# Weight-slot allocation and overlap of the output projection, feed-forward and store phases in the last stage of a DiT block

A Trainium2 kernel in raw Bass for eight cores, reviewed for correctness before it was run.

## The reference

~~~python
import math
import jax, jax.numpy as jnp
from jax import lax
import numpy as np
D_MODEL = 2048
BATCH = 8
SEQ = 2048
DEPTH = 1
GRID_W = 64
CTX_LEN = 256
HEAD_DIM = 128
N_HEADS = 8
N_KV_HEADS = 2
Q_PER_KV = N_HEADS // N_KV_HEADS
ATTN_W = N_HEADS * HEAD_DIM
KV_W = N_KV_HEADS * HEAD_DIM
POOL_WINDOWS = (2, 4, 8, 16)
N_POOL_GROUPS = len(POOL_WINDOWS)
POOL_W = D_MODEL // 2
POOL_GROUP_W = POOL_W // N_POOL_GROUPS
MIX_W = POOL_W + ATTN_W
PROJ_W = POOL_W + ATTN_W + 2 * KV_W
D_FF = ((8 * D_MODEL // 3 + 255) // 256) * 256
ROPE_THETA = 10000.0
AXIS_ROT = HEAD_DIM // 2
Q_BLOCK = 128
EPS = 1e-6
N_MOD = 6
kernel_name = "hybrid_pool_gqa_dit_block"
def _rmsnorm(x, g):
    xf = x.astype(jnp.float32)
    y = xf * lax.rsqrt(jnp.mean(xf * xf, axis=-1, keepdims=True) + EPS)
    return (y * g.astype(jnp.float32)).astype(x.dtype)
def _split_proj(p):
    pool = p[..., :POOL_W]
    q = p[..., POOL_W:POOL_W + ATTN_W]
    k = p[..., POOL_W + ATTN_W:POOL_W + ATTN_W + KV_W]
    v = p[..., POOL_W + ATTN_W + KV_W:]
    return pool, q, k, v
def _heads_q(q):
    B, T, _ = q.shape
    return q.reshape(B, T, N_KV_HEADS, Q_PER_KV, HEAD_DIM)
def _heads_kv(k):
    B, T, _ = k.shape
    return k.reshape(B, T, N_KV_HEADS, HEAD_DIM)
def _axial_angles(T):
    n_rows = T // GRID_W
    rows = jnp.repeat(jnp.arange(n_rows, dtype=jnp.float32), GRID_W)
    cols = jnp.tile(jnp.arange(GRID_W, dtype=jnp.float32), n_rows)
    freqs = ROPE_THETA ** (-jnp.arange(0, AXIS_ROT, 2, dtype=jnp.float32) / AXIS_ROT)
    ang = jnp.concatenate([rows[:, None] * freqs, cols[:, None] * freqs], axis=-1)
    return jnp.cos(ang), jnp.sin(ang)
def _rope_2d(x, cos, sin):
    extra = x.ndim - 3
    cos = cos.reshape(cos.shape[0], *([1] * extra), cos.shape[-1])
    sin = sin.reshape(sin.shape[0], *([1] * extra), sin.shape[-1])
    xf = x.astype(jnp.float32).reshape(*x.shape[:-1], HEAD_DIM // 2, 2)
    x1, x2 = xf[..., 0], xf[..., 1]
    out = jnp.stack([x1 * cos - x2 * sin, x1 * sin + x2 * cos], axis=-1)
    return out.reshape(x.shape).astype(x.dtype)
def _attend(q, k, v):
    B, T = q.shape[0], q.shape[1]
    nb = T // Q_BLOCK
    scale = 1.0 / math.sqrt(HEAD_DIM)
    qb = q.reshape(B, nb, Q_BLOCK, N_KV_HEADS, Q_PER_KV, HEAD_DIM).transpose(1, 0, 2, 3, 4, 5)
    def one_block(q_blk):
        s = jnp.einsum('bqkgd,bskd->bkgqs', q_blk, k,
                       preferred_element_type=jnp.float32) * scale
        p = jax.nn.softmax(s, axis=-1).astype(v.dtype)
        return jnp.einsum('bkgqs,bskd->bqkgd', p, v)
    o = lax.map(one_block, qb)
    return o.transpose(1, 0, 2, 3, 4, 5).reshape(B, T, ATTN_W)
def _pool_mixer(u, w_grp, scale):
    B, T, _ = u.shape
    uf = u.astype(jnp.float32).reshape(B, T, N_POOL_GROUPS, POOL_GROUP_W)
    cs = jnp.concatenate([jnp.zeros_like(uf[:, :1]), jnp.cumsum(uf, axis=1)], axis=1)
    t = jnp.arange(T)[:, None]
    half = jnp.array(POOL_WINDOWS, dtype=jnp.int32)[None, :] // 2
    lo = jnp.clip(t - half, 0, T)
    hi = jnp.clip(t + half, 0, T)
    gi = jnp.arange(N_POOL_GROUPS)[None, :]
    win_mean = (cs[:, hi, gi] - cs[:, lo, gi]) / (hi - lo).astype(jnp.float32)[None, :, :, None]
    pooled = (win_mean - uf).astype(u.dtype)
    mixed = jnp.einsum('btgc,gcd->btgd', pooled, w_grp).reshape(B, T, POOL_W)
    return mixed * scale
def _swiglu(h, w_gate, w_up, w_down):
    return (jax.nn.silu(h @ w_gate) * (h @ w_up)) @ w_down
def setup_inputs(seed: int = 0) -> dict:
    key = jax.random.key(seed)
    ks = jax.random.split(key, 18)
    f32 = jnp.float32
    def nrm(k, shape, fan_in, mult=1.0):
        return jax.random.normal(k, shape, f32) * (mult * fan_in ** -0.5)
    return {
        "x": jax.random.normal(ks[0], (BATCH, SEQ, D_MODEL), f32),
        "c": jax.random.normal(ks[1], (BATCH, D_MODEL), f32),
        "ctx": jax.random.normal(ks[2], (BATCH, CTX_LEN, D_MODEL), f32),
        "c_ctx": jax.random.normal(ks[3], (D_MODEL,), f32),
        "w_ada": nrm(ks[4], (DEPTH, D_MODEL, N_MOD * D_MODEL), D_MODEL, 0.5),
        "b_ada": 0.02 * jax.random.normal(ks[5], (DEPTH, N_MOD * D_MODEL), f32),
        "norm_mix": 1.0 + 0.05 * jax.random.normal(ks[6], (DEPTH, D_MODEL), f32),
        "norm_ffn": 1.0 + 0.05 * jax.random.normal(ks[7], (DEPTH, D_MODEL), f32),
        "w_in": nrm(ks[8], (DEPTH, D_MODEL, PROJ_W), D_MODEL),
        "pool_w": nrm(ks[9], (DEPTH, N_POOL_GROUPS, POOL_GROUP_W, POOL_GROUP_W), POOL_GROUP_W),
        "pool_scale": 1.0 + 0.1 * jax.random.normal(ks[10], (DEPTH, POOL_W), f32),
        "q_norm": 1.0 + 0.05 * jax.random.normal(ks[11], (DEPTH, HEAD_DIM), f32),
        "k_norm": 1.0 + 0.05 * jax.random.normal(ks[12], (DEPTH, HEAD_DIM), f32),
        "w_out": nrm(ks[13], (DEPTH, MIX_W, D_MODEL), MIX_W),
        "w_gate": nrm(ks[14], (DEPTH, D_MODEL, D_FF), D_MODEL),
        "w_up": nrm(ks[15], (DEPTH, D_MODEL, D_FF), D_MODEL),
        "w_down": nrm(ks[16], (DEPTH, D_FF, D_MODEL), D_FF),
        "final_norm": 1.0 + 0.05 * jax.random.normal(ks[17], (D_MODEL,), f32),
    }
def reference(x, c, ctx, c_ctx, w_ada, b_ada, norm_mix, norm_ffn, w_in, pool_w,
              pool_scale, q_norm, k_norm, w_out, w_gate, w_up, w_down, final_norm):
    T = x.shape[1]
    cos, sin = _axial_angles(T)
    for layer in range(DEPTH):
        mod_lat = jax.nn.silu(c) @ w_ada[layer] + b_ada[layer]
        mod_ctx = jax.nn.silu(c_ctx) @ w_ada[layer] + b_ada[layer]
        sh_m, sc_m, g_m, sh_f, sc_f, g_f = jnp.split(mod_lat, N_MOD, axis=-1)
        csh_m, csc_m, cg_m, csh_f, csc_f, cg_f = jnp.split(mod_ctx, N_MOD, axis=-1)
        last = layer == DEPTH - 1
        hc = _rmsnorm(ctx, norm_mix[layer]) * (1.0 + csc_m) + csh_m
        if last:
            kv_c = hc @ w_in[layer][:, POOL_W + ATTN_W:]
            k_c, v_c = kv_c[..., :KV_W], kv_c[..., KV_W:]
        else:
            p_c, q_c, k_c, v_c = _split_proj(hc @ w_in[layer])
        k_c = _rmsnorm(_heads_kv(k_c), k_norm[layer])
        v_c = _heads_kv(v_c)
        hx = _rmsnorm(x, norm_mix[layer]) * (1.0 + sc_m[:, None]) + sh_m[:, None]
        p_x, q_x, k_x, v_x = _split_proj(hx @ w_in[layer])
        q_x = _rope_2d(_rmsnorm(_heads_q(q_x), q_norm[layer]), cos, sin)
        k_x = _rope_2d(_rmsnorm(_heads_kv(k_x), k_norm[layer]), cos, sin)
        k_all = jnp.concatenate([k_c, k_x], axis=1)
        v_all = jnp.concatenate([v_c, _heads_kv(v_x)], axis=1)
        attn_x = _attend(q_x, k_all, v_all)
        pool_x = _pool_mixer(p_x, pool_w[layer], pool_scale[layer])
        mix_x = jnp.concatenate([pool_x, attn_x], axis=-1) @ w_out[layer]
        if not last:
            q_c = _rmsnorm(_heads_q(q_c), q_norm[layer])
            attn_c = _attend(q_c, k_c, v_c)
            pool_c = _pool_mixer(p_c, pool_w[layer], pool_scale[layer])
            ctx = ctx + cg_m * (jnp.concatenate([pool_c, attn_c], axis=-1) @ w_out[layer])
            hfc = _rmsnorm(ctx, norm_ffn[layer]) * (1.0 + csc_f) + csh_f
            ctx = ctx + cg_f * _swiglu(hfc, w_gate[layer], w_up[layer], w_down[layer])
        x = x + g_m[:, None] * mix_x
        hf = _rmsnorm(x, norm_ffn[layer]) * (1.0 + sc_f[:, None]) + sh_f[:, None]
        x = x + g_f[:, None] * _swiglu(hf, w_gate[layer], w_up[layer], w_down[layer])
    return _rmsnorm(x, final_norm)
~~~

## The kernel before

This version passed the check below.

Parts that the change does not touch are left out, as marked.

~~~python
import contextlib
import math
import numpy as np
import concourse.bass as bass
import concourse.mybir as mybir
from concourse.bass_utils import run_bass_kernel_spmd
F32 = mybir.dt.float32
BF16 = mybir.dt.bfloat16
AF = mybir.ActivationFunctionType
ALU = mybir.AluOpType
AX = mybir.AxisListType
T = 2048
D = 2048
CTX = 256
DFF = 5632
NF = 44
EPS = 1e-6
POOL_WINDOWS = (2, 4, 8, 16)
ENGS = ("pe", "act", "dve", "pool", "sp")
GRAIN = 256
class Sched:
    def __init__(self):
# ... lines 23 to 27 left out
    @staticmethod
    def _flat(keys):
        out = []
        for k in keys:
# ... lines 32 to 56 left out
    def _emit_waits(self, eng, toks, skip_self):
        for k in sorted(toks):
# ... lines 59 to 63 left out
            self.seen[eng][k] = v
            self.prog[eng].append(("wait", k, v))
    def _record(self, tok, reads, writes):
        k, v = tok
# ... lines 68 to 74 left out
    def op(self, eng, fns, reads=(), writes=()):
# ... lines 76 to 78 left out
        toks = self._collect(eng, reads, writes)
        self._emit_waits(eng, toks, skip_self=(eng == "pe"))
        self.cnt[eng] = self.cnt.get(eng, 0) + 1
        tok = (eng, self.cnt[eng])
        self.prog[eng].append(("op", fns, eng, 1))
        self._record(tok, reads, writes)
        return tok
    def dma(self, queue, out, in_, group, reads=(), writes=(), slow=False):
        reads, writes = self._flat(reads), self._flat(writes)
        toks = self._collect(queue, reads, writes)
# ... lines 89 to 95 left out
        return tok
    def final_wait(self, eng, groups):
        toks = {g: self.cnt[g] for g in groups if self.cnt.get(g, 0) > 0}
        self._emit_waits(eng, toks, skip_self=False)
    def generate(self, nc):
        keys = [k for k, v in self.cnt.items() if v > 0]
        with contextlib.ExitStack() as st:
            sems = {k: st.enter_context(nc.semaphore("s_" + str(k))) for k in keys}
# ... lines 104 to 121 left out
class Buf:
    def __init__(self, arena, width, off, shape, dt):
        self.off, self.shape = off, list(shape)
        self.esz = 4 if dt == F32 else 2
# ... lines 126 to 155 left out
def build_program():
    nc = bass.Bass("TRN2", target_bir_lowering=False)
    def din(name, shape):
        return nc.dram_tensor(name, list(shape), F32, kind="ExternalInput").ap()
# ... lines 160 to 166 left out
    gqk_d = din("gqk", [2, 128])
    fn_d = din("fn", [D])
    win_d = din("win", [5, 128, 16, 512])
    pw_d = din("pw", [128, 4, 2, 256])
    wo_d = din("wo", [8, 128, 4096])
    wgu_d = din("wgu", [NF, 128, 4096])
    wd_d = din("wd", [16, 128, 11 * 512])
    cmat_d = din("cmat", [128, 21, 128])
    rope_d = din("rope", [128, 2, 16, 64])
    pfix_d = din("pfix", [128, 4, 2, 8])
    crow_d = din("crow", [D])
    grow_d = nc.dram_tensor("grow", [2, 128, 16], F32, kind="Internal").ap()
    out_d = nc.dram_tensor("out", [T, D], F32, kind="ExternalOutput").ap()
    s = Sched()
    with contextlib.ExitStack() as st:
        ARENA_W = 53200
        arena = st.enter_context(nc.sbuf_tensor("arena", [128, ARENA_W], F32))
        P = [st.enter_context(nc.psum_tensor("ps%d" % i, [128, 1024], F32)) for i in range(4)]
        def buf(off, shape, dt):
            return Buf(arena, ARENA_W, off, shape, dt)
        def bank(b):
            return P[b // 2][:, (b % 2) * 512:(b % 2) * 512 + 512]
        def bank_bf(b, n):
            return bank(b).bitcast(BF16)[:, 0:n * 128].rearrange("p (a b) -> p a b", a=n)
        def ps(b):
            return ("ps", b)
        O_QT, O_CP, O_GB, O_SM, O_OV = 0, 32768, 65536, 90112, 93696
        QT = buf(O_QT, [128, 8, T], BF16)
        CP = buf(O_CP, [128, 8, T], BF16)
        GB = buf(O_GB, [128, 3, D], F32)
        small = {"o": O_SM}
        def sm(shape, dt):
            b = buf(small["o"], shape, dt)
            small["o"] += b.nb
            assert small["o"] <= O_OV
            return b.ap
        ident = sm([128, 128], BF16)
# ... lines 204 to 217 left out
        def cat(j):
            return (CP, j) if j < 8 else (QT, j - 8)
        def cat_ap(j, c0, c1):
            b_, jj = cat(j)
            return b_.ap[:, jj, c0:c1]
        def cat_k(j, c0, c1):
            b_, jj = cat(j)
            return b_.k(jj, (c0, c1))
        HX = [buf(O_OV + g * 16384, [128, 16, 512], BF16) for g in range(4)]
        U = [buf(O_OV + 65536 + i * 16384, [128, 16, 512], BF16) for i in range(2)]
        kT = buf(O_OV + 98304, [128, 2, T + CTX], BF16)
        V = buf(O_OV + 107520, [128, 18, 2, 130], BF16)
        gS = buf(O_OV + 116992, [128, 2, 128], F32)
        assert V.end <= gS.off and gS.end <= ARENA_W * 4
        wring = [buf(O_CP + i * 16384, [128, 16, 512], BF16) for i in range(2)]
        xt = [buf(O_QT + i * 8192, [128, D], F32) for i in range(2)] + [buf(O_GB + 8192 + i * 8192, [128, D], F32) for i in range(2)]
        ashift = [buf(kT.off, [128, 16, 512], BF16), buf(O_QT + 16384, [128, 16, 512], BF16)]
        xn = [buf(O_QT + 16384 + i * 4096, [128, D], BF16) for i in range(4)] + [buf(U[1].off + i * 4096, [128, D], BF16) for i in range(4)]
        hxc = buf(O_QT, [128, 16, 256], BF16)
        o = O_GB
        rope = buf(o, [128, 2, 16, 64], F32); o += 8192
        junk = buf(o, [128, 512], F32); o += 2048
        qn = [buf(o + i * 2048, [128, 512], F32) for i in range(2)]; o += 4096
        t1 = buf(o, [128, 512], F32); o += 2048
        t2 = buf(o, [128, 512], F32); o += 2048
        qr = [buf(o + i * 1024, [128, 512], BF16) for i in range(2)]; o += 2048
        tabs = [buf(o + i * 1024, [128, 2, 128], F32) for i in range(4)]; o += 4096
        assert o <= O_SM
        wt = [buf(HX[0].off + i * 8192, [128, D], F32) for i in range(3)]
        crow = buf(HX[0].off + 24576, [128, D], F32)
        o = HX[2].off
        bands = buf(o, [128, 20, 128], BF16); o += 5120
        poolw = buf(o, [128, 4, 2, 256], BF16); o += 4096
        assert o <= HX[2].end
        o = HX[3].off
        pooled = [buf(o + i * 2048, [128, 2, 512], BF16) for i in range(2)]; o += 4096
        E = [buf(o + i * 2048, [128, 1024], BF16) for i in range(4)]; o += 8192
        osb = [buf(o + i * 1024, [128, 512], BF16) for i in range(2)]; o += 2048
        assert o <= HX[3].end
        x1 = buf(O_OV, [128, 8, D], F32)
        o = x1.end
        ring = [buf(o + i * 11264, [128, 5632], BF16) for i in range(2)]; o += 22528
        sg = [buf(o + i * 2048, [128, 512], F32) for i in range(2)]; o += 4096
        tmp3 = [buf(o + i * 2048, [128, 512], F32) for i in range(2)]; o += 4096
        actT = buf(o, [128, 11, 1024], BF16)
        xn3 = [buf(o + 4096 + i * 4096, [128, D], BF16) for i in range(4)]; o += 22528
        assert o <= ARENA_W * 4, o
        s.dma("sp", cc, cc_d, "g_cc", writes=["cc"])
        s.dma("sp", bcol, bcol_d, "g_sm0", writes=["bcol"])
        s.dma("sp", vecs, vecs_d, "g_sm1", writes=["vecs"])
        s.dma("pool", ident, cmat_d[:, 0, :], "g_id", writes=["ident"])
        s.op("act", lambda e: e.activation(out=sc2[:, :, 0], in_=cc[:, 0, :], func=AF.Silu), reads=["cc"], writes=["sc2a"])
        s.op("act", lambda e: e.activation(out=sc2[:, :, 1], in_=cc[:, 1, :], func=AF.Silu), reads=["cc"], writes=["sc2b"])
        def wada_mods(ch, slot, b):
            part = ch // 4
            base = part * 16 + (ch % 4) * 4
            modps = bank(b)[:, 0:128].rearrange("p (a b) -> p a b", b=2)
            def piece(blk):
                s.op("pe", [lambda e, kc=kc: e.matmul(modps[:, base + blk, :], lhsT=slot.ap[:, kc, blk * 128:(blk + 1) * 128], rhs=sc2[:, kc, :],
                                                      start=(kc == 0), stop=(kc == 15)) for kc in range(16)],
                     reads=[slot.k(), "sc2a", "sc2b"], writes=[ps(b)])
                if blk == 3:
                    s.op("dve", lambda e: e.tensor_tensor(out=modsb[:, base:base + 4, :], in0=modps[:, base:base + 4, :],
                                                          in1=bcol[:, base:base + 4].unsqueeze(2).to_broadcast([128, 4, 2]), op=ALU.add),
                         reads=[ps(b), "bcol"], writes=["mod%d" % part, ("mod", ch)])
            return [lambda blk=blk: piece(blk) for blk in range(4)]
        def win_load(n, sl, after=()):
            s.dma("pool", wring[sl].ap, win_d[n], "g_w%d" % sl, reads=after, writes=[wring[sl].k()])
        def wada_load(ch, dst, group, after=()):
            s.dma("pool", dst.ap, wada_d[ch], group, reads=after, writes=[dst.k()])
        def row_src(k):
            return x_d[k * 128:(k + 1) * 128, :] if k < 16 else ctx_d[(k - 16) * 128:(k - 15) * 128, :]
        def xt_of(k):
# ... lines 291 to 293 left out
        def x_load(k, after=()):
            t_ = xt_of(k)
            s.dma("pool", t_.ap, row_src(k), "g_x%d" % xt.index(t_), reads=after, writes=[t_.k()])
        def x_rows(k):
            t_, n_ = xt_of(k), xn_of(k)
            sl = k % 4
            ss, rs = xst[:, sl:sl + 1], xst[:, 4 + sl:5 + sl]
            s.op("act", lambda e: e.activation(out=n_.ap, in_=t_.ap, func=AF.Square, accum_out=ss), reads=[t_.k()], writes=[n_.k(), ("ss", sl)])
            s.op("act", lambda e: e.activation(out=ss, in_=ss, func=AF.Sqrt, scale=1.0 / D, bias=EPS), reads=[("ss", sl)], writes=[("ss", sl)])
            s.op("dve", lambda e: e.reciprocal(out=rs, in_=ss), reads=[("ss", sl)], writes=[("rs", sl)])
            s.op("dve", lambda e: e.tensor_scalar(out=n_.ap, in0=t_.ap, scalar1=rs, scalar2=None, op0=ALU.mult), reads=[t_.k(), ("rs", sl)], writes=[n_.k(), ("row", k)])
        tcnt = {"i": 0}
        def x_turn(g, jp):
            nt = 4 if g < 4 else 2
            b = 4 + tcnt["i"] % 3
            W = nt * 128
            for half in range(2):
                j = 2 * jp + half
                dst = bank(b).bitcast(BF16)[:, half * 512:half * 512 + W]
                s.op("pe", [lambda e, q_=q_, j=j, dst=dst: e.transpose(out=dst[:, q_ * 128:(q_ + 1) * 128], in_=xn_of(4 * g + q_).ap[:, j * 128:(j + 1) * 128], identity=ident)
                            for q_ in range(nt)],
                     reads=[xn_of(4 * g + q_).k((j * 128, (j + 1) * 128)) for q_ in range(nt)] + ["ident"], writes=[ps(b)])
            src = bank(b).bitcast(BF16).rearrange("p (a t) -> p a t", a=2)[:, :, 0:W]
            j2 = (2 * jp, 2 * jp + 2)
            if g < 4:
                dst, dk = HX[g].ap[:, j2[0]:j2[1], :], HX[g].k(j2)
            else:
                dst, dk = hxc.ap[:, j2[0]:j2[1], :], hxc.k(j2)
            if tcnt["i"] % 2 == 0:
                s.op("dve", lambda e: e.tensor_copy(out=dst, in_=src), reads=[ps(b)], writes=[dk])
            else:
                s.op("act", lambda e: e.activation(out=dst, in_=src, func=AF.Copy), reads=[ps(b)], writes=[dk])
            tcnt["i"] += 1
        def scale_win(slot, kcs):
            for kc in kcs:
                s.op("dve", lambda e, kc=kc: e.tensor_scalar(out=slot.ap[:, kc, :], in0=slot.ap[:, kc, :], scalar1=ABv[:, 0, kc:kc + 1], scalar2=None, op0=ALU.mult),
                     reads=[slot.k(kc), ("AB0", kc // 4)], writes=[slot.k(kc)])
        def modulate(g):
            a = 0 if g < 4 else 1
            for j in range(16):
                h_ = HX[g] if g < 4 else hxc
                v, vk = h_.ap[:, j, :], h_.k(j)
                s.op("dve", lambda e, j=j, v=v: e.tensor_scalar(out=v, in0=v, scalar1=ABv[:, a, j:j + 1], scalar2=modsb[:, j, a:a + 1], op0=ALU.mult, op1=ALU.add),
                     reads=[vk, ("AB%d" % a, j // 4), ("mod", j // 4)], writes=[vk])
        def inproj(slot, t, b, kcs=range(16), ctx=False):
            src, t = (hxc, t) if ctx else (HX[t // 4], t % 4)
            s.op("pe", [lambda e, kc=kc: e.matmul(bank(b), lhsT=src.ap[:, kc, t * 128:(t + 1) * 128], rhs=slot.ap[:, kc, :], start=(kc == 0), stop=(kc == 15)) for kc in kcs],
                 reads=[slot.k((kcs[0], kcs[-1] + 1)), src.k((kcs[0], kcs[-1] + 1), (t * 128, (t + 1) * 128))], writes=[ps(b)])
        def u_out(n, t, b):
            u_ = U[n]
            if t % 2:
                s.op("dve", lambda e: e.tensor_copy(out=u_.ap[:, t, :], in_=bank(b)), reads=[ps(b)], writes=[u_.k(t)])
            else:
                s.op("act", lambda e: e.activation(out=u_.ap[:, t, :], in_=bank(b), func=AF.Copy), reads=[ps(b)], writes=[u_.k(t)])
        ascale = [wring[1], HX[2], HX[3], ashift[0]]
        for k in range(4):
            x_load(k)
        wada_load(4, ascale[0], "g_a0")
        s.dma("sp", gqk[:, 0, :], gqk_d[0].partition_broadcast(128), "g_sm0", writes=["gq"])
        s.dma("sp", gqk[:, 1, :], gqk_d[1].partition_broadcast(128), "g_sm1", writes=["gk"])
        s.dma("sp", pfix, pfix_d, "g_pfix", writes=["pfix"])
        for k in range(4):
            x_rows(k)
            x_load(k + 4)
        win_load(0, 0)
        for c in range(1, 4):
            wada_load(4 + c, ascale[c], "g_a%d" % c)
        for jp in range(8):
            x_turn(0, jp)
        for k in range(4, 8):
            x_rows(k)
            x_load(k + 4)
        KT = 7
# ... lines 367 to 474 left out
        def st_square(n):
            kind, t, wn = items[n]
            b = (n + 4) % 6
            W = nh_of(n) * 128
# ... lines 479 to 497 left out
        def st_rope(n, part):
            kind, t, wn = items[n]
            nh = nh_of(n)
            W = nh * 128
# ... lines 502 to 555 left out
        def pool_pieces(idx):
# ... lines 557 to 559 left out
            Ug = U[g // 2]
            def window(kc, b):
                c0 = (g % 2) * 256 + kc * 128
                fns, rk = [], []
# ... lines 564 to 576 left out
                if i in (0, 3):
                    lo, e_ = (0, 0) if i == 0 else (504, 1)
                    s.op("dve", lambda e: e.tensor_tensor(out=pl.ap[:, kc, lo:lo + 8], in0=bank(b)[:, lo:lo + 8], in1=pfix[:, g, e_, :], op=ALU.mult),
                         reads=[ps(b), "pfix"], writes=[pl.k(kc)])
            def mix(dc, b):
                c = g * 2 + dc
                s.op("pe", [lambda e, kc=kc: e.matmul(bank(b), lhsT=poolw.ap[:, g, kc, dc * 128:(dc + 1) * 128], rhs=pl.ap[:, kc, :], start=(kc == 0), stop=(kc == 1)) for kc in range(2)],
                     reads=[poolw.k(g), pl.k()], writes=[ps(b)])
                s.op("dve", lambda e: e.tensor_scalar(out=CP.ap[:, c, i * 512:(i + 1) * 512], in0=bank(b), scalar1=vecs[:, 32 + c:33 + c], scalar2=None, op0=ALU.mult),
                     reads=[ps(b), "vecs"], writes=[CP.k(c, (i * 512, (i + 1) * 512))])
            return [lambda: window(0, 6), lambda: window(1, 6), lambda: mix(0, 6), lambda: mix(1, 6)]
        units = [(i, h) for i in range(4) for h in range(8)]
        steps = [(u, pr) for u in range(32) for pr in range(9)]
        ot = P[2][:].rearrange("p (a c) -> p a c", a=2)
        def emit_qk(si):
            u, pr = steps[si]
            i, h = units[u]
            pp = si % 2
            s.op("pe", [lambda e, c=c: e.matmul(P[pp][:, c * 512:(c + 1) * 512], lhsT=kT.ap[:, h // 4, (2 * pr + c) * 128:(2 * pr + c + 1) * 128],
                                                rhs=QT.ap[:, h, i * 512:(i + 1) * 512], start=True, stop=True) for c in range(2)],
                 reads=[kT.k(h // 4, (2 * pr * 128, (2 * pr + 2) * 128)), QT.k(h, (i * 512, (i + 1) * 512))], writes=[ps(2 * pp), ps(2 * pp + 1)])
            s.op("act", lambda e: e.activation(out=E[si % 4].ap, in_=P[pp][:], func=AF.Exp), reads=[ps(2 * pp), ps(2 * pp + 1)], writes=[E[si % 4].k()])
        def emit_pv(si):
# ... lines 600 to 604 left out
            for c in range(2):
                ch = 2 * pr + c
                for qb in range(4):
                    fns.append(lambda e, c=c, ch=ch, qb=qb: e.matmul(bank(4 + qb // 2)[:, (qb % 2) * 129:(qb % 2) * 129 + 129],
                                                                     lhsT=Eb.ap[:, c * 512 + qb * 128:c * 512 + (qb + 1) * 128], rhs=V.ap[:, ch, g, 0:129],
                                                                     start=(ch == 0 and qb % 2 == 0), stop=(ch == 17), skip_group_check=True))
            s.op("pe", fns, reads=[Eb.k(), V.k((2 * pr, 2 * pr + 2))], writes=[ps(4), ps(5)])
            if pr == 8:
                r_, ob = rD[u % 2], osb[u % 2]
                s.op("dve", lambda e: e.reciprocal(out=r_.rearrange("p (a b) -> p a b", a=2), in_=ot[:, :, 128:258:129]), reads=[ps(4), ps(5)], writes=[("rD", u % 2)])
                s.op("dve", lambda e: e.tensor_tensor(out=ob.ap.rearrange("p (a b c) -> p a b c", a=2, b=2), in0=ot[:, :, 0:258].rearrange("p a (b c) -> p a b c", b=2)[:, :, :, 0:128],
                                                      in1=r_.rearrange("p (a b) -> p a b", a=2).unsqueeze(3).to_broadcast([128, 2, 2, 128]), op=ALU.mult),
                     reads=[ps(4), ps(5), ("rD", u % 2)], writes=[ob.k()])
        def emit_ot(u):
            i, h = units[u]
            ob = osb[u % 2]
            pT = bank_bf(7, 4)
            s.op("pe", [lambda e, qb=qb: e.transpose(out=pT[:, qb, :], in_=ob.ap[:, qb * 128:(qb + 1) * 128], identity=ident) for qb in range(4)],
                 reads=[ob.k(), "ident"], writes=[ps(7)])
            s.op("dve", lambda e: e.tensor_copy(out=QT.ap[:, h, i * 512:(i + 1) * 512], in_=bank(7).bitcast(BF16)[:, 0:512]), reads=[ps(7)], writes=[QT.k(h, (i * 512, (i + 1) * 512))])
        fill = {}
        for u in range(0, 32, 2):
            for at, f in zip((1, 6, 10, 15), pool_pieces(u // 2)):
                fill[u * 9 + at] = f
        at_si = {"i": -1}
        wn = {"i": 0}
        def attention_step():
            si = at_si["i"]
            at_si["i"] += 1
            if si + 1 < len(steps):
                emit_qk(si + 1)
            if si in fill:
                fill[si]()
            if si >= 1:
                emit_pv(si - 1)
            if si >= 9 and si < len(steps) and steps[si][1] == 4:
                emit_ot(steps[si][0] - 1)
            if 0 <= si < len(steps) and steps[si][1] in ((2, 4, 7) if steps[si][0] % 2 else (2, 4)) and wn["i"] < 64:
                wt_sum(wn["i"])
                wn["i"] += 1
        NI = len(items)
        for n in range(NI + 4):
            def has(m):
                return 0 <= m < NI
            if has(n):
# ... lines 650 to 652 left out
                if n == NI - 7:
                    s.dma("sp", crow.ap, crow_d.partition_broadcast(128), "g_sm0", writes=[crow.k()])
                    for blk in range(3):
                        wt_load(blk)
                if n == NI - 1:
                    s.op("act", lambda e: e.activation(out=crow.ap, in_=crow.ap, func=AF.Silu), reads=[crow.k()], writes=[crow.k()])
                if n == NI - 3:
                    s.dma("pool", poolw.ap, pw_d, "g_pw", writes=[poolw.k()])
                    s.dma("pool", bands.ap, cmat_d[:, 1:21, :], "g_bands", writes=[bands.k()])
            if has(n - 1):
                st_square(n - 1)
            if has(n - 4):
                st_out(n - 4)
            if has(n - 2):
                st_rope(n - 2, 0)
            if has(n - 1):
                st_reduce(n - 1)
            if has(n - 2):
                st_rope(n - 2, 1)
            if has(n - 1):
                st_scale(n - 1)
            if has(n - 2):
                st_rope(n - 2, 2)
            if has(n - 3):
                st_turn(n - 3)
            if n >= NI:
                attention_step()
        while at_si["i"] <= len(steps):
            attention_step()
        emit_ot(31)
        s.dma("sp", GB.ap[:, 2, :], fn_d.partition_broadcast(128), "g_sm0", writes=[GB.k(2)])
        s.op("dve", lambda e: e.scalar_tensor_tensor(out=ABv[:, 2, :], in0=modf[:, 32:48], scalar=1.0, in1=vecs[:, 16:32], op0=ALU.add, op1=ALU.mult),
             reads=[("mfp", 2), "vecs"], writes=["AB2"])
        items3 = []
        for p in range(2):
            items3 += [("wo", k) for k in range(8)]
            for q in range(4):
                items3 += [("wgu", 11 * q + f) for f in range(11)] + [("wd", 4 * q + n) for n in range(4)]
        r3 = {"next": 0, "cons": 0}
        def ring3_load():
            i = r3["next"]
            if i >= len(items3):
                return
            kind, k = items3[i]
            src = {"wo": wo_d, "wgu": wgu_d, "wd": wd_d}[kind][k]
            W = 5632 if kind == "wd" else 4096
            s.dma("pool", ring[i % 2].ap[:, 0:W], src, "g_r3_%d" % (i % 2), writes=[ring[i % 2].k((0, W))])
            r3["next"] += 1
        def ring3_take():
            i = r3["cons"]
            r3["cons"] += 1
            return ring[i % 2]
        ssp = stat[:, 16:48].rearrange("p (a b) -> p a b", a=8)
        tcount = {"i": 0}
        def evac_residual(b, t, n, gidx, squares):
            tb, jb = tmp3[tcount["i"] % 2], sg[tcount["i"] % 2]
            tcount["i"] += 1
            cr = (n * 512, (n + 1) * 512)
            xs = x1.ap[:, t, cr[0]:cr[1]]
            s.op("dve", lambda e: e.tensor_tensor(out=tb.ap, in0=bank(b), in1=GB.ap[:, gidx, cr[0]:cr[1]], op=ALU.mult), reads=[ps(b), GB.k(gidx, cr)], writes=[tb.k()])
            s.op("dve", lambda e: e.tensor_tensor(out=xs, in0=tb.ap, in1=xs, op=ALU.add), reads=[tb.k(), x1.k(t, cr)], writes=[x1.k(t, cr)])
            if squares:
                s.op("act", lambda e: e.activation(out=jb.ap, in_=xs, func=AF.Square, accum_out=ssp[:, t, n:n + 1]), reads=[x1.k(t, cr)], writes=[jb.k(), ("ssp", t, n)])
        def rstd_of(t):
            ss, rs = stat[:, 48 + t:49 + t], stat[:, 56 + t:57 + t]
            s.op("dve", lambda e: e.tensor_reduce(out=ss, in_=ssp[:, t, :], axis=AX.X, op=ALU.add), reads=[("ssp", t, n_) for n_ in range(4)], writes=[("ss3", t)])
            s.op("act", lambda e: e.activation(out=ss, in_=ss, func=AF.Sqrt, scale=1.0 / D, bias=EPS), reads=[("ss3", t)], writes=[("ss3", t)])
            s.op("dve", lambda e: e.reciprocal(out=rs, in_=ss), reads=[("ss3", t)], writes=[("rs3", t)])
            return rs
        def x1_load(p, t):
            r0 = p * 1024 + t * 128
            s.dma("sp", x1.ap[:, t, :], x_d[r0:r0 + 128, :], "g_x3%d" % (t % 2), writes=[x1.k(t)])
        def outproj_part(c0, n, kh, slot, tiles):
            w3 = slot.ap[:, 0:4096].rearrange("p (k c) -> p k c", k=8)
            for t in tiles:
                tr = (c0 + t * 128, c0 + (t + 1) * 128)
                s.op("pe", [lambda e, kc=kc, t=t, tr=tr: e.matmul(bank(t), lhsT=cat_ap(kh * 8 + kc, *tr), rhs=w3[:, kc, :],
                                                                  start=(kh == 0 and kc == 0), stop=(kh == 1 and kc == 7)) for kc in range(8)],
                     reads=[slot.k((0, 4096))] + [cat_k(kh * 8 + kc, *tr) for kc in range(8)], writes=[ps(t)])
                if kh == 1:
                    evac_residual(t, t, n, 0, True)
        def normalize(st_):
            for q_ in range(4):
                t = st_ * 4 + q_
                rs = rstd_of(t)
                s.op("act", lambda e, t=t, q_=q_, rs=rs: e.activation(out=xn3[q_].ap, in_=x1.ap[:, t, :], func=AF.Copy, scale=rs),
                     reads=[("rs3", t), x1.k(t)], writes=[xn3[q_].k()])
        def transposed(c0, st_, jh, b0):
            cr = (c0 + st_ * 512, c0 + (st_ + 1) * 512)
            for jp in range(4):
                b = b0 + jp
                for half in range(2):
                    j = jh * 8 + 2 * jp + half
                    dst = bank(b).bitcast(BF16)[:, half * 512:half * 512 + 512]
                    s.op("pe", [lambda e, j=j, q_=q_, dst=dst: e.transpose(out=dst[:, q_ * 128:(q_ + 1) * 128], in_=xn3[q_].ap[:, j * 128:(j + 1) * 128], identity=ident)
                                for q_ in range(4)],
                         reads=[xn3[q_].k((j * 128, (j + 1) * 128)) for q_ in range(4)] + ["ident"], writes=[ps(b)])
                for half in range(2):
                    j = jh * 8 + 2 * jp + half
                    src = bank(b).bitcast(BF16)[:, half * 512:half * 512 + 512]
                    hf = cat_ap(j, *cr)
                    if jp % 2 == 0:
                        s.op("dve", lambda e, j=j, src=src, hf=hf: e.tensor_scalar(out=hf, in0=src, scalar1=ABv[:, 2, j:j + 1], scalar2=modf[:, 16 + j:17 + j],
                                                                                   op0=ALU.mult, op1=ALU.add),
                             reads=[ps(b), "AB2", ("mfp", 1)], writes=[cat_k(j, *cr)])
                    else:
                        s.op("act", lambda e, j=j, src=src, hf=hf: e.activation(out=hf, in_=src, func=AF.Identity, scale=ABv[:, 2, j:j + 1], bias=modf[:, 16 + j:17 + j]),
                             reads=[ps(b), "AB2", ("mfp", 1)], writes=[cat_k(j, *cr)])
        unit = {"i": 0}
        def gate_up(c0, fl, st_, slot):
            u = unit["i"]
            unit["i"] += 1
            w4 = slot.ap[:, 0:4096].rearrange("p (g k c) -> p g k c", g=2, k=16)
            gb_, ub_ = 2 * (u % 4), 2 * (u % 4) + 1
            cr = (c0 + st_ * 512, c0 + (st_ + 1) * 512)
            for g_, b in ((0, gb_), (1, ub_)):
                s.op("pe", [lambda e, kc=kc, g_=g_, b=b: e.matmul(bank(b), lhsT=w4[:, g_, kc, :], rhs=cat_ap(kc, *cr), start=(kc == 0), stop=(kc == 15)) for kc in range(16)],
                     reads=[slot.k((g_ * 2048, (g_ + 1) * 2048))] + [cat_k(kc, *cr) for kc in range(16)], writes=[ps(b)])
            sgb = sg[u % 2]
            ar = (st_ * 512, (st_ + 1) * 512)
            s.op("act", lambda e: e.activation(out=sgb.ap, in_=bank(gb_), func=AF.Silu), reads=[ps(gb_)], writes=[sgb.k()])
            s.op("dve", lambda e: e.tensor_tensor(out=actT.ap[:, fl, ar[0]:ar[1]], in0=bank(ub_), in1=sgb.ap, op=ALU.mult),
                 reads=[ps(ub_), sgb.k()], writes=[actT.k(fl, ar)])
        for _ in range(2):
            ring3_load()
        for t in range(8):
            x1_load(0, t)
        for p in range(2):
            c0 = p * 1024
            for n in range(3):
                for kh in range(2):
                    slot = ring3_take()
                    outproj_part(c0, n, kh, slot, range(8))
                    ring3_load()
            sl0, sl1 = ring3_take(), ring3_take()
            outproj_part(c0, 3, 0, sl0, range(4))
            outproj_part(c0, 3, 1, sl1, range(4))
            normalize(0)
            outproj_part(c0, 3, 0, sl0, range(4, 8))
            ring3_load()
            outproj_part(c0, 3, 1, sl1, range(4, 8))
            ring3_load()
            transposed(c0, 0, 0, 0)
            transposed(c0, 0, 1, 0)
            normalize(1)
            for q in range(4):
                f0 = 0
                if q == 0:
                    sl0, sl1 = ring3_take(), ring3_take()
                    unit["i"] = 0
                    gate_up(c0, 0, 0, sl0)
                    gate_up(c0, 1, 0, sl1)
                    transposed(c0, 1, 0, 4)
                    transposed(c0, 1, 1, 4)
                    gate_up(c0, 0, 1, sl0)
                    ring3_load()
                    gate_up(c0, 1, 1, sl1)
                    ring3_load()
                    f0 = 2
                for fl in range(f0, 11):
                    slot = ring3_take()
                    for st_ in range(2):
                        gate_up(c0, fl, st_, slot)
                    ring3_load()
                for n in range(4):
                    slot = ring3_take()
                    w3 = slot.ap.rearrange("p (k c) -> p k c", k=11)
                    for t in range(8):
                        s.op("pe", [lambda e, fl=fl, t=t, w3=w3: e.matmul(bank(t), lhsT=actT.ap[:, fl, t * 128:(t + 1) * 128], rhs=w3[:, fl, :], start=(fl == 0), stop=(fl == 10))
                                    for fl in range(11)],
                             reads=[slot.k(), actT.k(None, (t * 128, (t + 1) * 128))], writes=[ps(t)])
                        evac_residual(t, t, n, 1, q == 3)
                    ring3_load()
            for t in range(8):
                rs = rstd_of(t)
                s.op("dve", lambda e, t=t, rs=rs: e.scalar_tensor_tensor(out=x1.ap[:, t, :], in0=x1.ap[:, t, :], scalar=rs, in1=GB.ap[:, 2, :], op0=ALU.mult, op1=ALU.mult),
                     reads=[x1.k(t), ("rs3", t), GB.k(2)], writes=[x1.k(t)])
                s.dma("sp", out_d[c0 + t * 128:c0 + (t + 1) * 128, :], x1.ap[:, t, :], "g_st%d" % (t % 2), reads=[x1.k(t)])
                if p == 0 and t >= 1:
                    x1_load(1, t - 1)
            if p == 0:
                x1_load(1, 7)
        s.final_wait("sp", ["g_st0", "g_st1"])
        s.generate(nc)
    return nc
def _pool_consts():
    cm = np.zeros((128, 21, 128), np.float32)
    cm[:, 0, :] = np.eye(128, dtype=np.float32)
    pfix = np.zeros((128, 4, 2, 8), np.float32)
    sidx = np.arange(128)[:, None]
    tidx = np.arange(128)[None, :]
    for g, w in enumerate(POOL_WINDOWS):
        h = w // 2
        inwin = ((sidx >= tidx - h) & (sidx < tidx + h)).astype(np.float32)
        eye = np.eye(128, dtype=np.float32)
        self_ = inwin - w * eye
        prev = (sidx - 128 >= tidx - h).astype(np.float32)
        nxt = (sidx + 128 < tidx + h).astype(np.float32)
        cnt_first = np.minimum(np.arange(128) + h, T) - np.maximum(np.arange(128) - h, 0)
        first = inwin - np.diag(cnt_first.astype(np.float32))
        tl = np.arange(128) + (T - 128)
        cnt_last = np.minimum(tl + h, T) - np.maximum(tl - h, 0)
        last = inwin - np.diag(cnt_last.astype(np.float32))
        for k, mtx in enumerate((self_, prev, nxt, first, last)):
            cm[:, 1 + g * 5 + k, :] = mtx
        pfix[:, g, 0, :] = 1.0 / cnt_first[0:8]
        pfix[:, g, 1, :] = 1.0 / cnt_last[120:128]
    return cm, pfix
def _rope_tables():
    n_rows = T // 64
    rows = np.repeat(np.arange(n_rows, dtype=np.float32), 64)
    cols = np.tile(np.arange(64, dtype=np.float32), n_rows)
    freqs = (np.float32(10000.0) ** (-np.arange(0, 64, 2, dtype=np.float32) / np.float32(64))).astype(np.float32)
    ang = np.concatenate([rows[:, None] * freqs, cols[:, None] * freqs], axis=-1).astype(np.float32)
    cos = np.cos(ang).astype(np.float32).reshape(16, 128, 64).transpose(1, 0, 2)
    sin = np.sin(ang).astype(np.float32).reshape(16, 128, 64).transpose(1, 0, 2)
    return np.ascontiguousarray(np.stack([cos, sin], axis=1))
def _prep_shared(c_ctx, w_ada, b_ada, norm_mix, norm_ffn, w_in, pool_w, pool_scale, q_norm, k_norm, w_out, w_gate, w_up, w_down, final_norm):
# ... lines 871 to 881 left out
    pw = np.ascontiguousarray(np.asarray(pool_w, f)[0].reshape(4, 2, 128, 256).transpose(2, 0, 1, 3))
    wo = np.asarray(w_out, f)[0].reshape(2, 8, 128, 4, 512).transpose(3, 0, 2, 1, 4)
    wo = np.ascontiguousarray(wo).reshape(8, 128, 4096)
    wg = np.asarray(w_gate, f)[0].reshape(16, 128, NF, 128).transpose(2, 1, 0, 3)
    wu = np.asarray(w_up, f)[0].reshape(16, 128, NF, 128).transpose(2, 1, 0, 3)
    wgu = np.ascontiguousarray(np.stack([wg, wu], axis=2)).reshape(NF, 128, 4096)
    wd = np.asarray(w_down, f)[0].reshape(4, 11, 128, 4, 512).transpose(0, 3, 2, 1, 4)
    wd = np.ascontiguousarray(wd).reshape(16, 128, 11 * 512)
    cm, pfix = _pool_consts()
    return dict(wada=wada, wadat=wadat, bcol=bcol, vecs=vecs, gqk=gqk, fn=np.ascontiguousarray(np.asarray(final_norm, f)), win=win, pw=pw,
                wo=wo, wgu=wgu, wd=wd, cmat=cm, rope=_rope_tables(), pfix=pfix)
def make_in_maps(x, c, ctx, c_ctx, **wts):
    shared = _prep_shared(c_ctx, **wts)
# ... lines 895 to 899 left out
    for b in range(8):
# ... lines 901 to 905 left out
        m["crow"] = np.ascontiguousarray(c[b])
        maps.append(m)
    return maps
def kernel(x, c, ctx, c_ctx, w_ada, b_ada, norm_mix, norm_ffn, w_in, pool_w, pool_scale, q_norm, k_norm,
# ... lines 910 to 917 left out
~~~

## The change

The change keeps the tensor engine fed in the last stage by holding more weight tiles on chip. It replaces the two-slot weight ring with named slots: a third one in the unused third of `GB` during the first half, and four more in the consumed columns of `CP` and `QT` during the second. Transposes are threaded between projection and gate matmuls, using smaller accumulation pieces that can start on the first ready chunks. The last down projection finishes a row tile at a time, so the final norm, the stores and the next half's loads overlap its matmuls.

~~~diff
--- before.py
+++ after.py
@@ -259,9 +259,9 @@
         ring = [buf(o + i * 11264, [128, 5632], BF16) for i in range(2)]; o += 22528
         sg = [buf(o + i * 2048, [128, 512], F32) for i in range(2)]; o += 4096
         tmp3 = [buf(o + i * 2048, [128, 512], F32) for i in range(2)]; o += 4096
         actT = buf(o, [128, 11, 1024], BF16)
-        xn3 = [buf(o + 4096 + i * 4096, [128, D], BF16) for i in range(4)]; o += 22528
+        xn3 = [buf(o + 6144 + i * 4096, [128, D], BF16) for i in range(4)]; o += 22528
         assert o <= ARENA_W * 4, o
         s.dma("sp", cc, cc_d, "g_cc", writes=["cc"])
         s.dma("sp", bcol, bcol_d, "g_sm0", writes=["bcol"])
         s.dma("sp", vecs, vecs_d, "g_sm1", writes=["vecs"])
@@ -679,30 +679,79 @@
                 attention_step()
         while at_si["i"] <= len(steps):
             attention_step()
         emit_ot(31)
-        s.dma("sp", GB.ap[:, 2, :], fn_d.partition_broadcast(128), "g_sm0", writes=[GB.k(2)])
         s.op("dve", lambda e: e.scalar_tensor_tensor(out=ABv[:, 2, :], in0=modf[:, 32:48], scalar=1.0, in1=vecs[:, 16:32], op0=ALU.add, op1=ALU.mult),
              reads=[("mfp", 2), "vecs"], writes=["AB2"])
+        class Slot:
+            def __init__(self, name, need, group, flat=None, rows=None):
+                self.name, self.need, self.group, self.flat, self.rows = name, need, group, flat, rows
+            def at(self, lo, n):
+                if self.flat is not None:
+                    return self.flat.ap[:, lo:lo + n]
+                b_, j0 = self.rows
+                return b_.ap[:, j0 + lo // 1024, lo % 1024:lo % 1024 + n]
+            def keys(self, lo, n):
+                if self.flat is not None:
+                    return self.flat.k((lo, lo + n))
+                b_, j0 = self.rows
+                out = []
+                for r in range(lo // 1024, (lo + n - 1) // 1024 + 1):
+                    c0, c1 = max(lo, r * 1024), min(lo + n, (r + 1) * 1024)
+                    out += b_.k(j0 + r, (c0 % 1024, (c1 - 1) % 1024 + 1))
+                return out
+            def load(self, src, W):
+                if self.flat is not None:
+                    s.dma("pool", self.flat.ap[:, 0:W], src, self.group, writes=[self.keys(0, W)])
+                    return
+                b_, j0 = self.rows
+                nr = W // 1024
+                s.dma("pool", b_.ap[:, j0:j0 + nr, 0:1024], src[:, 0:nr * 1024].rearrange("p (a b) -> p a b", b=1024), self.group, writes=[self.keys(0, nr * 1024)])
+                if W % 1024:
+                    s.dma("pool", self.at(nr * 1024, W % 1024), src[:, nr * 1024:W], self.group + "r", writes=[self.keys(nr * 1024, W % 1024)])
+        SA, SB = [Slot("AB"[i], ["AB"[i]], "g_r3_%d" % i, flat=ring[i]) for i in range(2)]
+        SC = Slot("C", ["C"], "g_r3_c", flat=buf(GB.off + 16384, [128, 4096], BF16))
+        SD = [Slot("D%d" % i, ["D%d" % i], "g_r3_d%d" % i, rows=((CP, CP, QT, QT)[i], (0, 4, 0, 4)[i])) for i in range(4)]
+        SX = Slot("X", ["D2", "D3"], "g_r3_x", rows=(QT, 0))
         items3 = []
+        used = {}
+        def put(kind, k, slots):
+            sl = min(slots, key=lambda c: max(used.get(r, -1) for r in c.need))
+            for r in sl.need:
+                used[r] = len(items3)
+            items3.append((kind, k, sl))
         for p in range(2):
-            items3 += [("wo", k) for k in range(8)]
+            many = [SA, SB, SC] if p == 0 else [SA, SB] + SD
+            for k in range(8):
+                put("wo", k, many if p == 0 or k > 1 else SD[0:2])
             for q in range(4):
-                items3 += [("wgu", 11 * q + f) for f in range(11)] + [("wd", 4 * q + n) for n in range(4)]
+                for f in range(11):
+                    put("wgu", 11 * q + f, many)
+                for n in range(4):
+                    put("wd", 4 * q + n, [SX] if (q == 3 and n == 3) else [SA, SB])
         r3 = {"next": 0, "cons": 0}
+        held = {}
         def ring3_load():
-            i = r3["next"]
-            if i >= len(items3):
-                return
-            kind, k = items3[i]
-            src = {"wo": wo_d, "wgu": wgu_d, "wd": wd_d}[kind][k]
-            W = 5632 if kind == "wd" else 4096
-            s.dma("pool", ring[i % 2].ap[:, 0:W], src, "g_r3_%d" % (i % 2), writes=[ring[i % 2].k((0, W))])
-            r3["next"] += 1
+            while r3["next"] < len(items3):
+                kind, k, sl = items3[r3["next"]]
+                if any(r in held for r in sl.need) or (r3["gate"] is not None and r3["next"] >= r3["gate"]):
+                    return
+                src = {"wo": wo_d, "wgu": wgu_d, "wd": wd_d}[kind][k]
+                sl.load(src, 5632 if kind == "wd" else 4096)
+                for r in sl.need:
+                    held[r] = r3["next"]
+                r3["next"] += 1
         def ring3_take():
             i = r3["cons"]
             r3["cons"] += 1
-            return ring[i % 2]
+            assert i < r3["next"], i
+            return items3[i][2]
+        def ring3_done(sl):
+            for r in sl.need:
+                del held[r]
+            ring3_load()
+        FIRST = 8 + 4 * 15
+        r3["gate"] = FIRST - 1
         ssp = stat[:, 16:48].rearrange("p (a b) -> p a b", a=8)
         tcount = {"i": 0}
         def evac_residual(b, t, n, gidx, squares):
             tb, jb = tmp3[tcount["i"] % 2], sg[tcount["i"] % 2]
@@ -722,34 +771,33 @@
         def x1_load(p, t):
             r0 = p * 1024 + t * 128
             s.dma("sp", x1.ap[:, t, :], x_d[r0:r0 + 128, :], "g_x3%d" % (t % 2), writes=[x1.k(t)])
         def outproj_part(c0, n, kh, slot, tiles):
-            w3 = slot.ap[:, 0:4096].rearrange("p (k c) -> p k c", k=8)
             for t in tiles:
                 tr = (c0 + t * 128, c0 + (t + 1) * 128)
-                s.op("pe", [lambda e, kc=kc, t=t, tr=tr: e.matmul(bank(t), lhsT=cat_ap(kh * 8 + kc, *tr), rhs=w3[:, kc, :],
+                s.op("pe", [lambda e, kc=kc, t=t, tr=tr: e.matmul(bank(t), lhsT=cat_ap(kh * 8 + kc, *tr), rhs=slot.at(kc * 512, 512),
                                                                   start=(kh == 0 and kc == 0), stop=(kh == 1 and kc == 7)) for kc in range(8)],
-                     reads=[slot.k((0, 4096))] + [cat_k(kh * 8 + kc, *tr) for kc in range(8)], writes=[ps(t)])
+                     reads=[slot.keys(0, 4096)] + [cat_k(kh * 8 + kc, *tr) for kc in range(8)], writes=[ps(t)])
                 if kh == 1:
                     evac_residual(t, t, n, 0, True)
         def normalize(st_):
             for q_ in range(4):
                 t = st_ * 4 + q_
                 rs = rstd_of(t)
                 s.op("act", lambda e, t=t, q_=q_, rs=rs: e.activation(out=xn3[q_].ap, in_=x1.ap[:, t, :], func=AF.Copy, scale=rs),
                      reads=[("rs3", t), x1.k(t)], writes=[xn3[q_].k()])
-        def transposed(c0, st_, jh, b0):
+        def transposed(c0, st_, jps, b0, nb):
             cr = (c0 + st_ * 512, c0 + (st_ + 1) * 512)
-            for jp in range(4):
-                b = b0 + jp
+            for jp in jps:
+                b = b0 + jp % nb
                 for half in range(2):
-                    j = jh * 8 + 2 * jp + half
+                    j = 2 * jp + half
                     dst = bank(b).bitcast(BF16)[:, half * 512:half * 512 + 512]
                     s.op("pe", [lambda e, j=j, q_=q_, dst=dst: e.transpose(out=dst[:, q_ * 128:(q_ + 1) * 128], in_=xn3[q_].ap[:, j * 128:(j + 1) * 128], identity=ident)
                                 for q_ in range(4)],
                          reads=[xn3[q_].k((j * 128, (j + 1) * 128)) for q_ in range(4)] + ["ident"], writes=[ps(b)])
                 for half in range(2):
-                    j = jh * 8 + 2 * jp + half
+                    j = 2 * jp + half
                     src = bank(b).bitcast(BF16)[:, half * 512:half * 512 + 512]
                     hf = cat_ap(j, *cr)
                     if jp % 2 == 0:
                         s.op("dve", lambda e, j=j, src=src, hf=hf: e.tensor_scalar(out=hf, in0=src, scalar1=ABv[:, 2, j:j + 1], scalar2=modf[:, 16 + j:17 + j],
@@ -758,82 +806,113 @@
                     else:
                         s.op("act", lambda e, j=j, src=src, hf=hf: e.activation(out=hf, in_=src, func=AF.Identity, scale=ABv[:, 2, j:j + 1], bias=modf[:, 16 + j:17 + j]),
                              reads=[ps(b), "AB2", ("mfp", 1)], writes=[cat_k(j, *cr)])
         unit = {"i": 0}
-        def gate_up(c0, fl, st_, slot):
+        def gate_up(c0, fl, st_, slot, between=(), kparts=((0, 16),)):
             u = unit["i"]
             unit["i"] += 1
-            w4 = slot.ap[:, 0:4096].rearrange("p (g k c) -> p g k c", g=2, k=16)
             gb_, ub_ = 2 * (u % 4), 2 * (u % 4) + 1
             cr = (c0 + st_ * 512, c0 + (st_ + 1) * 512)
             for g_, b in ((0, gb_), (1, ub_)):
-                s.op("pe", [lambda e, kc=kc, g_=g_, b=b: e.matmul(bank(b), lhsT=w4[:, g_, kc, :], rhs=cat_ap(kc, *cr), start=(kc == 0), stop=(kc == 15)) for kc in range(16)],
-                     reads=[slot.k((g_ * 2048, (g_ + 1) * 2048))] + [cat_k(kc, *cr) for kc in range(16)], writes=[ps(b)])
+                for k0, k1 in kparts:
+                    s.op("pe", [lambda e, kc=kc, g_=g_, b=b: e.matmul(bank(b), lhsT=slot.at(g_ * 2048 + kc * 128, 128), rhs=cat_ap(kc, *cr), start=(kc == 0), stop=(kc == 15)) for kc in range(k0, k1)],
+                         reads=[slot.keys(g_ * 2048, 2048)] + [cat_k(kc, *cr) for kc in range(k0, k1)], writes=[ps(b)])
+                kparts = ((0, 16),)
+                if g_ == 0:
+                    for f in between:
+                        f()
             sgb = sg[u % 2]
             ar = (st_ * 512, (st_ + 1) * 512)
             s.op("act", lambda e: e.activation(out=sgb.ap, in_=bank(gb_), func=AF.Silu), reads=[ps(gb_)], writes=[sgb.k()])
             s.op("dve", lambda e: e.tensor_tensor(out=actT.ap[:, fl, ar[0]:ar[1]], in0=bank(ub_), in1=sgb.ap, op=ALU.mult),
                  reads=[ps(ub_), sgb.k()], writes=[actT.k(fl, ar)])
-        for _ in range(2):
-            ring3_load()
+        def down(t, n, b, slot, squares):
+            s.op("pe", [lambda e, fl=fl: e.matmul(bank(b), lhsT=actT.ap[:, fl, t * 128:(t + 1) * 128], rhs=slot.at(fl * 512, 512), start=(fl == 0), stop=(fl == 10)) for fl in range(11)],
+                 reads=[slot.keys(0, 5632), actT.k(None, (t * 128, (t + 1) * 128))], writes=[ps(b)])
+            evac_residual(b, t, n, 1, squares)
+        def finish(p, t, parts=1):
+            r0 = p * 1024 + t * 128
+            rs = rstd_of(t)
+            W = D // parts
+            for i in range(parts):
+                cr = (i * W, (i + 1) * W)
+                v = x1.ap[:, t, cr[0]:cr[1]]
+                s.op("dve", lambda e, v=v, cr=cr: e.scalar_tensor_tensor(out=v, in0=v, scalar=rs, in1=GB.ap[:, 2, cr[0]:cr[1]], op0=ALU.mult, op1=ALU.mult),
+                     reads=[x1.k(t, cr), ("rs3", t), GB.k(2, cr)], writes=[x1.k(t, cr)])
+                s.dma("sp", out_d[r0:r0 + 128, cr[0]:cr[1]], v, "g_st%d" % ((t + i) % 4), reads=[x1.k(t, cr)])
+        ring3_load()
         for t in range(8):
             x1_load(0, t)
         for p in range(2):
             c0 = p * 1024
             for n in range(3):
                 for kh in range(2):
                     slot = ring3_take()
                     outproj_part(c0, n, kh, slot, range(8))
-                    ring3_load()
+                    ring3_done(slot)
             sl0, sl1 = ring3_take(), ring3_take()
             outproj_part(c0, 3, 0, sl0, range(4))
             outproj_part(c0, 3, 1, sl1, range(4))
             normalize(0)
             outproj_part(c0, 3, 0, sl0, range(4, 8))
-            ring3_load()
-            outproj_part(c0, 3, 1, sl1, range(4, 8))
-            ring3_load()
-            transposed(c0, 0, 0, 0)
-            transposed(c0, 0, 1, 0)
+            ring3_done(sl0)
+            for t in range(4, 8):
+                outproj_part(c0, 3, 1, sl1, [t])
+                if t == 6:
+                    transposed(c0, 0, (0, 1, 2), 0, 4)
+            transposed(c0, 0, (3, 4, 5, 6, 7), 0, 4)
+            ring3_done(sl1)
             normalize(1)
             for q in range(4):
                 f0 = 0
                 if q == 0:
-                    sl0, sl1 = ring3_take(), ring3_take()
+                    sl = [ring3_take() for _ in range(3)]
                     unit["i"] = 0
-                    gate_up(c0, 0, 0, sl0)
-                    gate_up(c0, 1, 0, sl1)
-                    transposed(c0, 1, 0, 4)
-                    transposed(c0, 1, 1, 4)
-                    gate_up(c0, 0, 1, sl0)
-                    ring3_load()
-                    gate_up(c0, 1, 1, sl1)
-                    ring3_load()
-                    f0 = 2
+                    def turns(*jps):
+                        return lambda: transposed(c0, 1, jps, 6, 2)
+                    gate_up(c0, 0, 0, sl[0], kparts=((0, 4), (4, 8), (8, 12), (12, 14), (14, 16)))
+                    gate_up(c0, 1, 0, sl[1], between=[turns(0, 1)])
+                    turns(2, 3)()
+                    gate_up(c0, 2, 0, sl[2], between=[turns(4, 5)])
+                    turns(6, 7)()
+                    for i in range(3):
+                        gate_up(c0, i, 1, sl[i], kparts=((0, 8), (8, 12), (12, 16)) if i == 0 else ((0, 16),))
+                        ring3_done(sl[i])
+                    f0 = 3
                 for fl in range(f0, 11):
                     slot = ring3_take()
                     for st_ in range(2):
                         gate_up(c0, fl, st_, slot)
+                    ring3_done(slot)
+                last = q == 3
+                if last:
+                    if p == 0:
+                        s.dma("sp", GB.ap[:, 2, :], fn_d.partition_broadcast(128), "g_sm0", writes=[GB.k(2)])
+                    r3["gate"] = None
                     ring3_load()
-                for n in range(4):
+                for n in range(2 if last else 4):
                     slot = ring3_take()
-                    w3 = slot.ap.rearrange("p (k c) -> p k c", k=11)
                     for t in range(8):
-                        s.op("pe", [lambda e, fl=fl, t=t, w3=w3: e.matmul(bank(t), lhsT=actT.ap[:, fl, t * 128:(t + 1) * 128], rhs=w3[:, fl, :], start=(fl == 0), stop=(fl == 10))
-                                    for fl in range(11)],
-                             reads=[slot.k(), actT.k(None, (t * 128, (t + 1) * 128))], writes=[ps(t)])
-                        evac_residual(t, t, n, 1, q == 3)
-                    ring3_load()
-            for t in range(8):
-                rs = rstd_of(t)
-                s.op("dve", lambda e, t=t, rs=rs: e.scalar_tensor_tensor(out=x1.ap[:, t, :], in0=x1.ap[:, t, :], scalar=rs, in1=GB.ap[:, 2, :], op0=ALU.mult, op1=ALU.mult),
-                     reads=[x1.k(t), ("rs3", t), GB.k(2)], writes=[x1.k(t)])
-                s.dma("sp", out_d[c0 + t * 128:c0 + (t + 1) * 128, :], x1.ap[:, t, :], "g_st%d" % (t % 2), reads=[x1.k(t)])
-                if p == 0 and t >= 1:
-                    x1_load(1, t - 1)
+                        down(t, n, t, slot, last)
+                    ring3_done(slot)
+                if last:
+                    sl = [ring3_take(), ring3_take()]
+                    for t in range(8):
+                        for i in range(2):
+                            down(t, 2 + i, (2 * t + i) % 8, sl[i], True)
+                        if t >= 1:
+                            finish(p, t - 1)
+                        if p == 0 and t >= 2:
+                            x1_load(1, t - 2)
+                    ring3_done(sl[0])
+                    ring3_done(sl[1])
+                    finish(p, 7, parts=1 if p == 0 else 4)
             if p == 0:
+                x1_load(1, 6)
                 x1_load(1, 7)
-        s.final_wait("sp", ["g_st0", "g_st1"])
+            if p == 0:
+                r3["gate"] = len(items3) - 1
+        s.final_wait("sp", ["g_st%d" % i for i in range(4)])
         s.generate(nc)
     return nc
 def _pool_consts():
     cm = np.zeros((128, 21, 128), np.float32)
~~~

## The check

The check is the build for the chip, then a run in the instruction-level simulator with its race detector on. The run must end, and the outputs must be finite and agree with the reference within bounds. The ways it can end:

A. it passes
B. a data race: two accesses to the same memory (SBUF, PSUM or DRAM) that nothing orders, a PSUM bank conflict among them
C. a semaphore race: a wait that different increments can meet, or an increment or clear that is not ordered with a wait and can change what the wait sees
D. deadlock or hang: instructions wait on each other for ever, whether the build finds the cycle, the simulator stops, or the run times out
E. NaN or inf turns up in an output or on the way
F. wrong values: finite, but they differ from the reference by more than the check allows
G. a read of memory that was never written or still holds another tile's data, or an access out of bounds
H. the build refuses the kernel: no space, an operand or instruction that the hardware rules do not allow, or a check of the builder such as low-precision accumulation
I. the chip stops the program with an error

## The review, before the run

**Slot order and build asserts.** Assignment is least recently used.
- In the first half, items 0–7 go A B C A B C A B, and 8, 9, 10 go C A B.
- The last group of that half ends C62, B63, A64, B65, A66, X67.
- The second half starts D0 68, D1 69, B70, A71, D2 72, D3 73, D0 74, D1 75, B76, A77, D2 78. It ends A132, B133, A134, X135.

Single takes always find their item loaded, because every earlier item has been released and each `ring3_done` reloads. The multiple takes use distinct slots: (6,7), (8,9,10), (66,67), (74,75), (76,77,78) and (134,135). `assert i < r3["next"]` holds for all of them.

**Gate.** `FIRST - 1` is 67, exactly the first SX item. It lifts after the last `gate_up`. Item 66 is still blocked by 64 at that point, so `ring3_done` of 64 loads 66, 67, 68 and 69. The second gate, 135, is set while `next` is far below it and is lifted in the same way.

**Slots over `CP`/`QT`.** They use columns 0–1023 only. Those columns hold the first half's activations, last read by its `gate_up` calls, which come earlier in program order. The second half works on columns 1024–2047. Loads carry `self.keys(...)`, so the scheduler makes the DMA wait for those reads. SX takes five full rows plus 512 columns of a sixth. Its remainder has its own group (`self.group + "r"`), and `slot.keys(0, 5632)` covers both. No `at()` call crosses a 1024 boundary, since its pieces are 128 or 512 wide.

**SC against the final-norm row.** `GB.off + 16384` with 8192 bytes is exactly `GB[2]`. Item 62 is its last use, and `fn_d` is loaded after that `gate_up`. The second half's `many` leaves SC out, so the row survives for both `finish` passes.

**`xn3` over `actT`.** Each `actT` row is 2048 bytes. An offset of 6144 frees rows 0–2, exactly the rows written by the three early `gate_up` calls. `xn3` ends at 6144 + 16384 = 22528, the end of `actT`: byte 212480 of 212800.

**PSUM.**
- Early units use banks 0/1, 2/3 and 4/5, while the turns use 6/7. The next unit takes 6/7 after the turns.
- At `t == 6` the transposes use banks 0–2 while bank 7 still holds an open partial sum. The Trainium skill's PSUM page states that a start clears only its own bank, so bank 7 is untouched.
- `kparts` keeps one start at `kc == 0` and one stop at `kc == 15`, with no other write to the bank between.
- In the tail, `(2 * t + i) % 8` is ordered by `ps(b)`.

**Transposed destinations.** `st_ = 0` overwrites columns already consumed by tiles 0–3. Tile 7 reads other columns.

**Tail.** `finish` needs all four `ssp` columns. `n` = 0 and 1 pass `last`, and `n` = 2 and 3 pass True. `x1_load(1, t - 2)` rewrites a row whose store is tracked through `x1.k`. Rows 0–5 load in the loop, and 6 and 7 after it.

**Semaphores.** Stores cover `g_st0` to `g_st3`, including the four-part last one (3, 0, 1, 2), and `final_wait` names all four. The DMA page of the Trainium skill warns about two in-flight DMAs sharing a semaphore. Each slot's reload waits for reads that already waited for the previous load. A first-half store group is reused only after its older store was waited for by an `x1_load`. In the second half, the final total is waited on.

**Closures and numerics.** Lambdas bind loop values or use function parameters, and the arithmetic is unchanged.

**Least trusted.** `out += b_.k(...)` in `Slot.keys` assumes that `k` yields an iterable of granule keys, and that body is not shown. If it returned one tuple, dependencies would be lost. Tuples such as `("ps", b)` serve as single keys and `_flat` flattens nested collections, so a list is very likely.

A 0.88, B 0.04, C 0.02, D 0.01, E 0.005, F 0.015, G 0.01, H 0.015, I 0.005

Forecast: A

## The result

The version passed the check. It also gave the right result on a Trainium2 chip.

## Why

The run passed and the chip gave the right result. No earlier try and no run with a part left out is shown, so the slips named below are not run.

**Weights over activations.** `SD` and `SX` put weights in columns 0–1023 of `CP` and `QT`. The tracker orders a load after the accesses recorded before it. It cannot help if a load is written in the code before a `gate_up` that still needs the old contents: that `gate_up` would read weights, in perfect order. So the place in program order decides.
- Item 67 is the first to use such a slot (`put("wd", 4 * q + n, [SX] if (q == 3 and n == 3) else [SA, SB])`).
- Loads go strictly in item order, and 66 sits on A, which 64 holds until after the last `gate_up`. Items 66 to 69 therefore load at `ring3_done` of 64.
- By this count the in-order loader alone already holds 67 back, and `r3["gate"] = FIRST - 1` is a second guard. With `SD` in the first half's `many`, the activations would have been overwritten too soon.

**The third slot and the norm row.** `SC` covers exactly `GB` row 2.
- Its last item is 62. The row is filled under `if p == 0:` after the last `gate_up` of that half, and the second half's list is `[SA, SB] + SD`.
- If the `fn_d` load had stayed in its old place, weights would have replaced the row before `finish` read it. Using `SC` in the second half would have spoiled it again, since `fn_d` is loaded only once.

**Takes that hold several slots.** (6,7), (8,9,10), (66,67), (74,75), (76,77,78) and (134,135) each name distinct slots, and each item is loaded before its take. The build runs `assert i < r3["next"], i`, so a miscount would stop there.

**PSUM.**
- When `t == 6`, transposes use banks 0–2, already emptied for tiles 0–3, while bank 7 holds the first half of tile 7's sum. The Trainium skill's PSUM page confines a clear to the bank being written.
- `transposed(c0, 1, jps, 6, 2)` uses banks 6 and 7, while the three early units use 0 to 5. The unit that takes 6/7 comes after the last turn.
- `kparts` splits one accumulation but keeps `start=(kc == 0)` and `stop=(kc == 15)`, so the sum opens and closes once.

**`xn3` over `actT`.** With `o + 6144`, the early rows 0–2 and `xn3` do not meet. The old 4096 would have let row 2's first 1024 bytes fall on chunks j = 0..3 of `xn3[0]`. Those were already turned by `turns(0, 1)`, so by count the move avoids an overlap that program order would have made harmless.

**Tail.**
- `finish(p, t - 1)` comes after all four column groups of that row have been summed, and `rstd_of` reads all four `ssp` keys.
- `x1_load(1, t - 2)` follows that row's store in the code, and the store's read of `x1.k(t, cr)` is recorded.
- Stores use four groups and `final_wait` names all four. Naming only the old two would have left stores without a final wait.

**Not settled.** The bodies of `_collect` and `Buf.k` and most of `dma` are not printed. That aliased buffers share keys is inferred from the pass. Neither run shows whether the overlap saves time.

## On a chip

A simulator pass leaves open the real timing of engines and DMAs. The PSUM bits left by an earlier program persist between kernels in one process, and every accumulation of this last stage opens with a start in the code; in the attention stage, which the change leaves alone, `start=(ch == 0 and qb % 2 == 0)` lets odd `qb` rely on the start of the even one in the same bank. The chip run gave the right result, but nothing shown measures speed.

## The review in hindsight

The forecast was right. The deciding step was the slot count: "Item 66 is still blocked by 64 at that point, so `ring3_done` of 64 loads 66, 67, 68 and 69." It places the first load over `CP` and `QT` after the last `gate_up`, which is what key tracking alone could not guarantee. The check of `SC` against `GB` row 2 was equally necessary and correct.

Two points stopped short. The review checked the gate under its own heading without noting that its own count makes it redundant here: item 67 cannot pass item 66. It also said that offset 6144 "frees rows 0–2" without asking what the old 4096 would have done. `ar = (st_ * 512, (st_ + 1) * 512)` and the order of the turns show that the overlap would have touched only consumed chunks.

The shared `g_sm0` group of the moved `fn_d` load was not discussed.

The doubt about `b_.k(...)` was reasonable with that body not printed, and the pass supports the reading it chose.

## What to carry to other kernels

When freed activation memory becomes weight storage, find the first load into it and the last reader of the old contents, and place both in code order. A dependency tracker orders accesses but does not protect data that a later instruction still needs. With an in-order loader, count out which earlier item holds each load back, and check that every multiple take names distinct slots already loaded. When a constant's load moves or store groups are added, check the last user of that memory and the list in the final wait.
